# A change to a kernel

A Trainium2 kernel in Tile for eight cores. Each change is traced through the code before it is run; then its result is given, and at the end why.

## The inputs

From the reference program:

~~~python
D_MODEL = 1024
BATCH = 1
SEQ = 512
DEPTH = 2
CHUNK = 64
EPS = 1e-6
HEAD_DIM = 64
H_A = D_MODEL // (2 * HEAD_DIM)
A_PREV_CHUNKS = 8
MAX_REL_DIST = 256
H_B = D_MODEL // (2 * HEAD_DIM)
H_B_KV = H_B // 4
B_WINDOW = 128
B_PREV_CHUNKS = B_WINDOW // CHUNK
ATTN_PROJ = 3 * H_A * HEAD_DIM + H_B * HEAD_DIM + 2 * H_B_KV * HEAD_DIM
D_INNER = 2 * D_MODEL
SSM_HEAD_DIM = 64
SSM_HEADS = D_INNER // SSM_HEAD_DIM
SSM_GROUPS = 4
SSM_STATE = 128
SSM_CONV = 4
SSD_CHUNK = 64
SSM_CONV_CH = D_INNER + 2 * SSM_GROUPS * SSM_STATE
SSM_PROJ = D_INNER + SSM_CONV_CH + SSM_HEADS
D_FF = ((8 * D_MODEL // 3 + 127) // 128) * 128
FFN_CONV = 3
kernel_name = "chunk_causal_hybrid_attn_ssd_convffn"
_drawn_inputs = setup_float32
def setup_float32(seed: int = 0) -> dict:
    key = jax.random.key(0)
    ks = jax.random.split(key, 24)
    n_even, n_odd = (DEPTH + 1) // 2, DEPTH // 2
    nrm = lambda k, shape, scale: jax.random.normal(k, shape, jnp.float32) * scale
    dt0 = jnp.exp(jax.random.uniform(ks[15], (n_odd, SSM_HEADS), jnp.float32,
                                     np.log(1e-3), np.log(1e-1)))
    return {
        "x": nrm(ks[0], (BATCH, SEQ, D_MODEL), 1.0),
        "norm_mix": 1.0 + nrm(ks[1], (DEPTH, D_MODEL), 0.05),
        "norm_ffn": 1.0 + nrm(ks[2], (DEPTH, D_MODEL), 0.05),
        "attn_w_in": nrm(ks[3], (n_even, D_MODEL, ATTN_PROJ), D_MODEL ** -0.5),
        "attn_w_out": nrm(ks[4], (n_even, (H_A + H_B) * HEAD_DIM, D_MODEL), ((H_A + H_B) * HEAD_DIM) ** -0.5),
        "relpos_table": nrm(ks[5], (n_even, H_A, 2 * MAX_REL_DIST + 1), 0.2),
        "q_norm_a": 1.0 + nrm(ks[6], (n_even, HEAD_DIM), 0.05),
        "k_norm_a": 1.0 + nrm(ks[7], (n_even, HEAD_DIM), 0.05),
        "q_norm_b": 1.0 + nrm(ks[8], (n_even, HEAD_DIM), 0.05),
        "k_norm_b": 1.0 + nrm(ks[9], (n_even, HEAD_DIM), 0.05),
        "sinks": nrm(ks[10], (n_even, H_B), 0.5),
        "ssm_w_in": nrm(ks[11], (n_odd, D_MODEL, SSM_PROJ), D_MODEL ** -0.5),
        "ssm_conv_w": nrm(ks[12], (n_odd, SSM_CONV, SSM_CONV_CH), SSM_CONV ** -0.5),
        "ssm_conv_b": nrm(ks[13], (n_odd, SSM_CONV_CH), 0.02),
        "ssm_dt_bias": dt0 + jnp.log(-jnp.expm1(-dt0)),
        "ssm_a_log": jnp.log(jax.random.uniform(ks[14], (n_odd, SSM_HEADS), jnp.float32, 1.0, 16.0)),
        "ssm_d": 1.0 + nrm(ks[16], (n_odd, SSM_HEADS), 0.1),
        "ssm_norm": 1.0 + nrm(ks[17], (n_odd, D_INNER), 0.05),
        "ssm_w_out": nrm(ks[18], (n_odd, D_INNER, D_MODEL), D_INNER ** -0.5),
        "ffn_w_in": nrm(ks[19], (DEPTH, D_MODEL, 2 * D_FF), D_MODEL ** -0.5),
        "ffn_conv_w": nrm(ks[20], (DEPTH, FFN_CONV, D_FF), FFN_CONV ** -0.5),
        "ffn_conv_b": nrm(ks[21], (DEPTH, D_FF), 0.02),
        "ffn_w_out": nrm(ks[22], (DEPTH, D_FF, D_MODEL), D_FF ** -0.5),
    }
def setup_float32(seed=0):
    import zlib
    import numpy as np
    out = dict(_drawn_inputs(seed))
    spreads = {}
    factors = {'q_norm_a': 8.0,
     'k_norm_a': 8.0,
     'q_norm_b': 5.695,
     'k_norm_b': 4.854,
     'sinks': 3.01,
     'ssm_conv_b': 2.855,
     'ffn_conv_b': 3.706,
     'relpos_table': 3.413}
    for name, (base, spread) in spreads.items():
        noise = np.random.default_rng([zlib.crc32(name.encode()), seed]).standard_normal(out[name].shape)
        drawn = base * np.exp(spread * noise) if base else spread * noise
        out[name] = __import__('jax').numpy.asarray(drawn.astype(out[name].dtype))
    for name, factor in factors.items():
        out[name] = (out[name] * factor).astype(out[name].dtype)
    return out
def setup_inputs():
    return {k: jnp.asarray(v).astype(jnp.bfloat16) for k, v in setup_float32(0).items()}
~~~

## The kernel

This version passes the check below.

~~~python
import numpy as np
import ml_dtypes
from concourse import mybir
import concourse.bass as bass
AX = ("core_a", "core_b", "hbm")
F32 = mybir.dt.float32
FR_ = mybir.dt.float32r
BF = mybir.dt.bfloat16
AF = mybir.ActivationFunctionType
OP = mybir.AluOpType
NEG = -1.0e30
EPS = 1e-6
G8 = [list(range(8))]
S = 512
NB = 2
T = S // NB
NT = T // 128
def input_shard_spec():
    return {
        "attn_w_out": (None, None, AX),
        "relpos_table": (None, AX, None),
        "sinks": (None, AX),
        "ssm_dt_bias": (None, AX),
        "ssm_a_log": (None, AX),
        "ssm_d": (None, AX),
        "ssm_w_out": (None, None, AX),
        "ffn_w_out": (None, None, AX),
    }
def _consts():
    bf = ml_dtypes.bfloat16
    ident = np.eye(128, dtype=np.float32)
    flip = ident[::-1].copy()
    kl = np.arange(128)[:, None]
    c = np.arange(256)[None, :]
    arel = np.abs(c - kl).astype(np.float32)
    mb = np.zeros((128, 256), np.float32)
    mb[64:, 0:64] = NEG
    mb[:64, 192:256] = NEG
    triu = np.where(np.arange(128)[None, :] >= kl, 1.0, 0.0).astype(np.float32)
    gt = (np.arange(128)[None, :] < kl).astype(np.float32)
    blk = np.zeros((128, 128), np.float32)
    blk[:64, :64] = 1.0 / 64
    blk[64:, 64:] = 1.0 / 64
    ones = np.ones((128, 128), np.float32)
    cb = np.concatenate([ident, flip, arel, mb, triu, gt, blk, ones, ones / 128], axis=1).astype(bf)
    cf = np.concatenate([ident, ident[:, 0:1]], axis=1).astype(np.float32)
    slopes = (2.0 ** (-np.arange(1, 9, dtype=np.float32))).reshape(8, 1).astype(np.float32)
    return cb, cf, slopes
def kernel(tc, ins, outs):
    nc = tc.nc
    out = outs[0]
    PE, V, A, GP, SP = nc.tensor, nc.vector, nc.scalar, nc.gpsimd, nc.sync
    pid = SP.partition_id()
    pid4 = pid // 4
    pid2 = pid // 2
    cbn, cfn, sln = _consts()
    cb_d = nc.inline_tensor(cbn, name="cb_d")
    cf_d = nc.inline_tensor(cfn, name="cf_d")
    sl_d = nc.inline_tensor(sln, name="sl_d")
    ext_d = nc.dram_tensor("ext_d", [640], BF)
    A.preload_act_table_set("natural_log_exp_and_others")
    import contextlib
    st = contextlib.ExitStack()
    with st:
        W = st.enter_context(tc.sbuf_pool(name="wts", bufs=1))
        ps = st.enter_context(tc.psum_pool(name="ps", bufs=8))
        wk = st.enter_context(tc.sbuf_pool(name="wk", bufs=2))
        def pt(shape, dt=F32, name="ps"):
            return ps.tile(shape, dt, tag="ps", name=name)
        def mm(o, l, r, start, stop, **kw):
            return PE.matmul(o, l, r, start=start, stop=stop, **kw)
        xin = wk.tile([128, 4, 1024], BF, name="xin", tag="aall")
        xsrc = ins["x"][0].rearrange("(t p) d -> p t d", p=128)
        cb = W.tile([128, 1408], BF, name="cb")
        PR = W.tile([128, 128], BF, name="PR")
        wa = W.tile([128, 8, 384], BF, name="wa")
        awi = ins["attn_w_in"]
        A.dma_start(out=cb[:], in_=cb_d[:, :])
        GP.dma_start(out=PR[0:16, :], in_=ins["norm_mix"].rearrange("l (k p) -> (l k) p", p=128))
        for r, nm, c0 in ((64, "q_norm_a", 0), (64, "q_norm_b", 64), (65, "k_norm_a", 0), (65, "k_norm_b", 64)):
            A.dma_start(out=PR[r:r + 1, c0:c0 + 64], in_=ins[nm][0:1, :])
        GP.dma_start(out=PR[16:32, :], in_=ins["norm_ffn"].rearrange("l (k p) -> (l k) p", p=128))
        GP.dma_start(out=PR[32:48, :], in_=ins["ssm_norm"].rearrange("l (k p) -> (l k) p", p=128))
        SP.dma_start(out=xin[:, 0, :], in_=xsrc[:, 0, :])
        cw = ins["ssm_conv_w"]
        for j, off in enumerate([pid * 64, 1536 + pid * 64, 512 + pid * 64, 2048 + pid4 * 64, 1024 + pid * 64, 2176 + pid4 * 64]):
            SP.dma_start(out=wa[:, :, j * 64:(j + 1) * 64],
                         in_=awi[0, :, bass.ds(off, 64)].rearrange("(k p) c -> p k c", p=128))
            if j in (0, 2, 4):
                SP.dma_start(out=xin[:, j // 2 + 1, :], in_=xsrc[:, j // 2 + 1, :])
        for tap in range(4):
            SP.dma_start(out=PR[48 + 2 * tap:50 + 2 * tap, :], in_=cw[0, tap, bass.ds(pid * 256, 256)].rearrange("(j p) -> j p", p=128))
        SP.dma_start(out=PR[56:60, :], in_=cw[0, :, bass.ds(2048 + pid2 * 128, 128)])
        SP.dma_start(out=PR[60:64, :], in_=cw[0, :, bass.ds(2560 + pid2 * 128, 128)])
        scb = ins["ssm_conv_b"]
        SP.dma_start(out=PR[66:68, :], in_=scb[0, bass.ds(pid * 256, 256)].rearrange("(j p) -> j p", p=128))
        SP.dma_start(out=PR[68:69, :], in_=scb[0:1, bass.ds(2048 + pid2 * 128, 128)])
        SP.dma_start(out=PR[69:70, :], in_=scb[0:1, bass.ds(2560 + pid2 * 128, 128)])
        tab = ins["relpos_table"]
        ext = W.tile([1, 640], BF, name="ext")
        GP.dma_start(out=ext[:, 0:385], in_=tab[0, 0:1, 128:513])
        V.tensor_copy(ext[:, 385:640], ext[:, 384:385].to_broadcast([1, 255]))
        GP.dma_start(out=ext_d[:].unsqueeze(0), in_=ext[:])
        bk = W.tile([128, 512], BF, name="bk")
        toe = bass.AP(ext_d[:].tensor, 1, [[1, 128], [1, 512]])
        GP.dma_start(out=bk[:], in_=toe)
        cf = W.tile([128, 129], F32, name="cf")
        GP.dma_start(out=cf[:], in_=cf_d[:, :])
        snk = W.tile([1, 2], BF, name="snk")
        GP.dma_start(out=snk[:, 0:1], in_=ins["sinks"][0:1, 0:1])
        slp = W.tile([1, 1], F32, name="slp")
        SP.dma_start(out=slp[:], in_=sl_d[bass.ds(pid, 1), :])
        xo = W.tile([128, 4, 128], BF, name="xo")
        SP.dma_start(out=xo[:], in_=ins["x"][0, :, bass.ds(pid * 128, 128)].rearrange("(t p) d -> p t d", p=128))
        wo = W.tile([128, 8, 128], BF, name="wo")
        awo = ins["attn_w_out"]
        SP.dma_start(out=wo[0:64], in_=awo[0, 0:512, :].rearrange("(r p) c -> p r c", p=64))
        SP.dma_start(out=wo[64:128], in_=awo[0, 512:1024, :].rearrange("(r p) c -> p r c", p=64))
        wf = [W.tile([128, 8, 736], BF, name=f"wf{l}") for l in range(2)]
        w2 = [W.tile([128, 8, 3, 128], BF, name=f"w2{l}") for l in range(2)]
        FR = W.tile([8, 354], BF, name="FR")
        fin_, fcw, fcb, fwo = ins["ffn_w_in"], ins["ffn_conv_w"], ins["ffn_conv_b"], ins["ffn_w_out"]
        V.memset(FR[:], 0.0)
        for l in range(2):
            GP.memset(wf[l][:, :, 704:736], 0.0)
            GP.memset(w2[l][96:128], 0.0)
        def load_ffn(l):
            for j in range(2):
                SP.dma_start(out=wf[l][:, :, j * 352:(j + 1) * 352],
                             in_=fin_[l, :, bass.ds(pid * 352 + j * 2816, 352)].rearrange("(k p) c -> p k c", p=128))
            if l == 0:
                SP.dma_start(out=FR[0:6, 0:352], in_=fcw[:, :, bass.ds(pid * 352, 352)].rearrange("l t c -> (l t) c"))
                SP.dma_start(out=FR[6:8, 0:352], in_=fcb[:, bass.ds(pid * 352, 352)])
            src = fwo[l].rearrange("(r q) c -> r q c", r=8)
            SP.dma_start(out=w2[l][:117], in_=src[:, 0:351, :].rearrange("r (p m) c -> p r m c", m=3))
            SP.dma_start(out=w2[l][117:118, :, 0, :], in_=src[:, 351:352, :].rearrange("r p c -> p r c"))
        load_ffn(0)
        ws = W.tile([128, 8, 772], BF, name="ws")
        swi = ins["ssm_w_in"]
        o = 0
        for off, n in ((pid * 256, 256), (2048 + pid * 256, 256), (4096 + pid2 * 128, 128), (4608 + pid2 * 128, 128), (5120 + pid * 4, 4)):
            SP.dma_start(out=ws[:, :, o:o + n], in_=swi[0, :, bass.ds(off, n)].rearrange("(k p) c -> p k c", p=128))
            o += n
        hr = W.tile([1, 3, 4], BF, name="hr")
        for j, nm in enumerate(("ssm_dt_bias", "ssm_a_log", "ssm_d")):
            GP.dma_start(out=hr[:, j, :], in_=ins[nm][0:1, :])
        wso = W.tile([128, 16, 128], BF, name="wso")
        SP.dma_start(out=wso[:], in_=ins["ssm_w_out"][0].rearrange("(k p) c -> p k c", p=128))
        load_ffn(1)
        ident, flip = cb[:, 0:128], cb[:, 128:256]
        arel, maskb, triu, gtm = cb[:, 256:512], cb[:, 512:768], cb[:, 768:896], cb[:, 896:1024]
        blk, ones, ones128 = cb[:, 1024:1152], cb[:, 1152:1280], cb[:, 1280:1408]
        identf, e0 = cf[:, 0:128], cf[:, 128:129]
        pP = pt([128, 128], BF)
        PE.transpose(pP[:, 0:70], PR[0:70, :], ident[0:70, 0:70])
        prm = W.tile([128, 70], F32, name="prm")
        V.tensor_copy(prm[:], pP[:, 0:70])
        g0 = prm[:, 0:8]
        wq = W.tile([128, 1], F32, name="wq")
        V.tensor_scalar(out=wq[:], in0=prm[:, 64:65], scalar1=0.125, scalar2=None, op0=OP.mult)
        wkk = prm[:, 65:66]
        pP2 = pt([128, 4])
        mm(pP2[:, 0:1], ones[0:1, :], snk[:, 0:1], True, True)
        onesf = W.tile([1, 128], F32, name="onesf")
        V.memset(onesf[:], 1.0)
        mm(pP2[:, 1:2], onesf[:], slp[:], True, True)
        ss = W.tile([128, 2], F32, name="ss")
        V.tensor_copy(ss[:], pP2[:, 0:2])
        sinkc = ss[:, 0:1]
        nslope = W.tile([128, 1], F32, name="nslope")
        V.tensor_scalar(out=nslope[:], in0=ss[:, 1:2], scalar1=-1.0, scalar2=None, op0=OP.mult)
        bB = W.tile([128, 256], BF, name="bB")
        V.scalar_tensor_tensor(out=bB[:], in0=arel, scalar=nslope[:], in1=maskb, op0=OP.mult, op1=OP.add)
        V.memset(bk[0:64, 0:64], NEG)
        epsc = W.tile([128, 1], F32, name="epsc")
        V.memset(epsc[:], EPS)
        onec = W.tile([128, 1], F32, name="onec")
        V.memset(onec[:], 1.0)
        def rsq(o_, i_, scale):
            p = o_.shape[0]
            A.activation(o_, i_, AF.Ln, bias=epsc[0:p], scale=scale)
            A.activation(o_, o_, AF.Exp, scale=-0.5)
        xT = wk.tile([128, 8, S], BF, name="xT", tag="aall")
        x0 = W.tile([128, S], F32, name="x0")
        whi = wk.tile([128, 8, 256], BF, name="whi", tag="gat", bufs=3)
        wlo = wk.tile([128, 8, 256], BF, name="wlo", tag="gat", bufs=3)
        for k in range(8):
            V.tensor_scalar(out=whi[:, k, :], in0=wa[:, k, 0:256], scalar1=prm[:, k:k + 1], scalar2=None, op0=OP.mult)
            V.scalar_tensor_tensor(out=wlo[:, k, :], in0=wa[:, k, 0:256], scalar=prm[:, k:k + 1], in1=whi[:, k, :], op0=OP.mult, op1=OP.subtract)
            V.tensor_scalar(out=wa[:, k, 256:384], in0=wa[:, k, 256:384], scalar1=prm[:, k:k + 1], scalar2=None, op0=OP.mult)
        for t in range(4):
            pX = pt([128, 8, 128], BF)
            for k in range(8):
                PE.transpose(pX[:, k, :], xin[:, t, k * 128:(k + 1) * 128], ident)
            if t % 2 == 0:
                A.activation(xT[:, :, t * 128:(t + 1) * 128], pX[:], AF.Copy)
            else:
                V.tensor_copy(xT[:, :, t * 128:(t + 1) * 128], pX[:])
        pX = pt([128, 4, 128], BF)
        for t in range(4):
            PE.transpose(pX[:, t, :], xo[:, t, :], ident)
        A.activation(x0[:], pX[:].rearrange("p a b -> p (a b)"), AF.Copy)
        qn = W.tile([128, 2, S], FR_, name="qn")
        zc = W.tile([128, 1], F32, name="zc")
        V.memset(zc[:], 0.0)
        V.tensor_copy(qn[64:128, 0, :], zc[64:128].to_broadcast([64, S]))
        V.tensor_copy(qn[0:64, 1, :], zc[0:64].to_broadcast([64, S]))
        kn = W.tile([128, S], FR_, name="kn")
        vT = W.tile([128, 4, 128], BF, name="vT")
        xres1 = W.tile([128, S], F32, name="xres1")
        xres = [xres1, x0, xres1]
        def collect(dst, src, pat, b):
            with tc.collective(replica_groups=G8, shared_outs=[dst], sems=1, stream=f"b{b}") as cc:
                (recv,) = cc.sems
                inc = cc.remote_dma_broadcast_einops(dst, src, remote_sem=recv, repeat=pat)
                cc.wait_inc(recv, inc, acquire=[dst])
        def attn_core(b):
            t0 = b * T
            tsl = slice(t0, t0 + T)
            rs, xsq = rstd_of(xT[:, :, tsl], True)
            pqk = pt([128, 2, T])
            for m in range(2):
                for k in range(8):
                    mm(pqk[:, m, :], whi[:, k, m * 128:(m + 1) * 128], xT[:, k, tsl], k == 0, False)
                    mm(pqk[:, m, :], wlo[:, k, m * 128:(m + 1) * 128], xT[:, k, tsl], False, k == 7)
            pv = pt([128, NT + 1, 128])
            for i in range(NT):
                for k in range(8):
                    mm(pv[:, i, :], xT[:, k, t0 + i * 128:t0 + (i + 1) * 128], wa[:, k, 256:384], k == 0, k == 7)
            for i in range(NT):
                for k in range(8):
                    mm(pv[:, NT, i:i + 1], xsq[:, k, i * 128:(i + 1) * 128], ones[:, 0:1], k == 0, k == 7)
            rsc = wk.tile([128, NT], F32, name="rsc")
            rsq(rsc[:], pv[:, NT, 0:NT], 1.0 / 1024)
            V.tensor_tensor(out=vT[:, b * NT:(b + 1) * NT, :], in0=pv[:, 0:NT, :], in1=rsc[:].unsqueeze(2).to_broadcast([128, NT, 128]), op=OP.mult)
            qk = wk.tile([128, 2, T], F32, name="qk", tag="f2", bufs=4)
            V.tensor_tensor(out=qk[:], in0=pqk[:], in1=rs[:].unsqueeze(1).to_broadcast([128, 2, T]), op=OP.mult)
            sqk = wk.tile([128, 2, T], BF, name="sqk")
            A.activation(sqk[:], qk[:], AF.Square)
            pms = pt([128, 2, T])
            mm(pms[:].rearrange("p a b -> p (a b)"), blk, sqk[:].rearrange("p a b -> p (a b)"), True, True)
            rqk = wk.tile([128, 2, T], F32, name="rqk", tag="f2", bufs=4)
            rsq(rqk[:], pms[:], 1.0)
            for h, P in enumerate((slice(0, 64), slice(64, 128))):
                V.scalar_tensor_tensor(out=qn[P, h, tsl], in0=qk[P, 0, :], scalar=wq[P], in1=rqk[P, 0, :], op0=OP.mult, op1=OP.mult)
            V.scalar_tensor_tensor(out=kn[:, tsl], in0=qk[:, 1, :], scalar=wkk, in1=rqk[:, 1, :], op0=OP.mult, op1=OP.mult)
            i0, i1 = b * NT, (b + 1) * NT - 1
            HA, HB = slice(0, 64), slice(64, 128)
            dgA = wk.tile([128, T], BF, name="dgA")
            dgB = wk.tile([128, T], BF, name="dgB")
            for i in range(i0, i1 + 1):
                io = (i - i0) * 128
                n = (i + 1) * 128
                pm = pt([128, 512])
                mm(pm[:, :n], qn[:, 0, i * 128:(i + 1) * 128], kn[:, 0:n], True, False)
                for j in range(i + 1):
                    D = i - j
                    mm(pm[:, j * 128:(j + 1) * 128], bk[:, D * 128:(D + 1) * 128], flip, False, j == i)
                mx = wk.tile([128, 1], F32, name="mx", bufs=4)
                V.reduce_max(mx[:], pm[:, :n], axis=mybir.AxisListType.X)
                V.tensor_scalar(out=dgA[:, io:io + 128], in0=ident, scalar1=mx[:], scalar2=-1.0, op0=OP.mult, op1=OP.mult)
                j0 = max(i - 1, 0)
                n = (i - j0 + 1) * 128
                pm2 = pt([128, 256])
                mm(pm2[:, :n], qn[:, 1, i * 128:(i + 1) * 128], kn[:, j0 * 128:(i + 1) * 128], True, False)
                for j in range(j0, i + 1):
                    D = i - j
                    mm(pm2[:, (j - j0) * 128:(j - j0 + 1) * 128], bB[:, D * 128:(D + 1) * 128], ident, False, j == i)
                mx2 = wk.tile([128, 1], F32, name="mx2", bufs=4)
                V.reduce_max(mx2[:], pm2[:, :n], axis=mybir.AxisListType.X)
                V.tensor_scalar(out=mx2[:], in0=mx2[:], scalar1=sinkc, scalar2=None, op0=OP.max)
                V.tensor_scalar(out=dgB[:, io:io + 128], in0=ident, scalar1=mx2[:], scalar2=-1.0, op0=OP.mult, op1=OP.mult)
            pA = wk.tile([128, 4, T], BF, name="pA")
            pB = wk.tile([128, NT + 1, T], BF, name="pB")
            def scores(j, ilo, ihi, H, bias, bl, dg, dst):
                n = (ihi - ilo + 1) * 128
                q0 = (ilo - i0) * 128
                pS = pt([128, T])
                D = ilo - j
                mm(pS[:, :n], kn[:, j * 128:(j + 1) * 128], qn[:, H, ilo * 128:(ihi + 1) * 128], True, False)
                mm(pS[:, :n], bl, bias[:, D * 128:D * 128 + n], False, False)
                mm(pS[:, :n], ones, dg[:, q0:q0 + n], False, True)
                A.activation(dst[:, q0:q0 + n], pS[:, :n], AF.Exp)
            for j in range(i1 + 1):
                scores(j, max(j, i0), i1, 0, bk, flip, dgA, pA[:, j, :])
            for j in range(max(i0 - 1, 0), i1 + 1):
                scores(j, max(j, i0), min(j + 1, i1), 1, bB, ident, dgB, pB[:, j - i0 + 1, :])
            pes = pt([128, T])
            mm(pes[:], ones, dgB[:], True, True)
            es = wk.tile([128, T], BF, name="es")
            A.activation(es[:], pes[:], AF.Exp, bias=sinkc)
            po = pt([128, 2, T])
            pd = pt([128, 2, T])
            for i in range(i0, i1 + 1):
                q = slice((i - i0) * 128, (i - i0 + 1) * 128)
                j0 = max(i - 1, 0)
                for j in range(i + 1):
                    mm(po[:, 0, q], vT[:, j, :], pA[:, j, q], j == 0, j == i)
                for j in range(j0, i + 1):
                    mm(po[:, 1, q], vT[:, j, :], pB[:, j - i0 + 1, q], j == j0, j == i)
                for j in range(i + 1):
                    mm(pd[:, 0, q], ones, pA[:, j, q], j == 0, j == i)
                for j in range(j0, i + 1):
                    mm(pd[:, 1, q], ones, pB[:, j - i0 + 1, q], j == j0, False)
                mm(pd[:, 1, q], ones128, es[:, q], False, True)
            rec = wk.tile([128, 2, T], F32, name="rec", tag="f2", bufs=4)
            A.activation(rec[:], pd[:], AF.Ln)
            A.activation(rec[:], rec[:], AF.Exp, scale=-1.0)
            ob = wk.tile([128, T], BF, name="ob", tag="xb")
            V.tensor_tensor(out=ob[HA], in0=po[HA, 0, :], in1=rec[HA, 0, :], op=OP.mult)
            V.tensor_tensor(out=ob[HB], in0=po[HB, 1, :], in1=rec[HB, 1, :], op=OP.mult)
            oall = wk.tile([128, 8, T], BF, name="oall", tag="gat", bufs=3)
            collect(oall[:], ob[:], "R p f -> S p R f", b)
            return oall
        def residual(b, psum, prev, nxt):
            tsl = slice(b * T, (b + 1) * T)
            xb = wk.tile([128, T], BF, name="xb")
            V.tensor_tensor(out=xb[:], in0=psum, in1=prev[:, tsl], op=OP.add)
            V.tensor_tensor(out=nxt[:, tsl], in0=psum, in1=prev[:, tsl], op=OP.add)
            xall = wk.tile([128, 8, T], BF, name="xall", tag="gat", bufs=3)
            collect(xall[:], xb[:], "R p f -> S p R f", b)
            return xall
        def attn_out(b, oall):
            p = pt([128, T])
            for r in range(8):
                mm(p[:], wo[:, r, :], oall[:, r, :], r == 0, r == 7)
            return residual(b, p[:], x0, xres[0])
        def rstd_of(xall, both=False):
            xsq = wk.tile([128, 8, T], BF, name="xsq")
            V.tensor_tensor(out=xsq[:, 0:4, :], in0=xall[:, 0:4, :], in1=xall[:, 0:4, :], op=OP.mult)
            A.activation(xsq[:, 4:8, :], xall[:, 4:8, :], AF.Square)
            p = pt([128, T])
            for k in range(8):
                mm(p[:], ones, xsq[:, k, :], k == 0, k == 7)
            rs = wk.tile([128, T], F32, name="rs")
            rsq(rs[:], p[:], 1.0 / 1024)
            return (rs, xsq) if both else rs
        def fold(w, n, gcol):
            for k in range(8):
                V.tensor_scalar(out=w[:, k, 0:n], in0=w[:, k, 0:n], scalar1=prm[:, gcol + k:gcol + k + 1], scalar2=None, op0=OP.mult)
        fw = W.tile([118, 3, 8], F32, name="fw")
        dgF = [W.tile([118, 3, 4, 118], BF, name=f"dgF{l}") for l in range(2)]
        def prep_ffn(l):
            if l == 0:
                pf = pt([118, 3, 8], BF)
                for m in range(3):
                    PE.transpose(pf[:, m, :], FR[0:8, m:m + 352:3], ident[0:8, 0:8])
                V.tensor_copy(fw[:], pf[:])
            fold(wf[l], 704, 16 + 8 * l)
            for m in range(3):
                for tap in range(4):
                    c = 3 * l + tap if tap < 3 else 6 + l
                    V.tensor_scalar(out=dgF[l][:, m, tap, :], in0=ident[0:118, 0:118], scalar1=fw[:, m, c:c + 1], scalar2=0.5, op0=OP.mult, op1=OP.mult)
        gb_ = W.tile([118, 3, S + 2], BF, name="gbuf")
        gbuf = [gb_, gb_]
        GP.memset(gb_[:, :, 0:2], 0.0)
        def ffn_in(l, b, xall):
            t0 = b * T
            rs = rstd_of(xall)
            banks = [pt([118, 2, T]) for _ in range(3)]
            order = [("g", 0), ("g", 1), ("g", 2), ("u", 2), ("u", 0), ("u", 1)]
            for idx, (kind, m) in enumerate(order):
                dst = banks[idx // 2][:, idx % 2, :]
                base = m if kind == "g" else 352 + m
                for k in range(8):
                    mm(dst, wf[l][:, k, base:base + 352:3], xall[:, k, :], k == 0, k == 7)
            rb = rs[0:118].unsqueeze(1)
            V.tensor_tensor(out=gbuf[l][:, 0:2, 2 + t0:2 + t0 + T], in0=banks[0][:], in1=rb.to_broadcast([118, 2, T]), op=OP.mult)
            V.tensor_tensor(out=gbuf[l][:, 2:3, 2 + t0:2 + t0 + T], in0=banks[1][:, 0:1, :], in1=rb, op=OP.mult)
            up = wk.tile([118, 3, T], BF, name="up")
            V.tensor_tensor(out=up[:, 2:3, :], in0=banks[1][:, 1:2, :], in1=rb, op=OP.mult)
            V.tensor_tensor(out=up[:, 0:2, :], in0=banks[2][:], in1=rb.to_broadcast([118, 2, T]), op=OP.mult)
            pc = [pt([118, 2, T]), pt([118, 1, T])]
            act = wk.tile([118, 3, T], BF, name="act")
            for m in range(3):
                d = pc[m // 2][:, m % 2, :]
                for tap in range(3):
                    mm(d, dgF[l][:, m, tap, :], gbuf[l][:, m, t0 + tap:t0 + tap + T], tap == 0, False)
                mm(d, dgF[l][:, m, 3, :], onesT[0:118, :], False, True)
            for h, (m0, m1) in enumerate(((0, 2), (2, 3))):
                n = m1 - m0
                e = wk.tile([118, 2, T], F32, name="e", tag="f2", bufs=4)
                A.activation(e[:, 0:n], pc[h][:], AF.Tanh)
                tt = wk.tile([118, 2, T], F32, name="tt", tag="f2", bufs=4)
                V.tensor_tensor(out=tt[:, 0:n], in0=pc[h][:], in1=up[:, m0:m1], op=OP.mult)
                V.scalar_tensor_tensor(out=act[:, m0:m1], in0=e[:, 0:n], scalar=1.0, in1=tt[:, 0:n], op0=OP.add, op1=OP.mult)
            aall = wk.tile([118, 8, 3 * T], BF, name="aall")
            collect(aall[:], act[:].rearrange("p m t -> p (m t)"), "R p f -> S p R f", b)
            return aall[:].rearrange("p r (m t) -> p r m t", m=3)
        onesT = W.tile([128, T], BF, name="onesT")
        V.memset(onesT[:], 1.0)
        def ffn_out(b, aall, prev, nxt):
            p = pt([128, T])
            for r in range(8):
                for m in range(3):
                    mm(p[:], w2[0][0:118, r, m, :], aall[:, r, m, :], r + m == 0, r == 7 and m == 2)
            return residual(b, p[:], prev, nxt)
        xbuf = W.tile([128, 4, S + 3], BF, name="xbuf")
        GP.memset(xbuf[:, :, 0:3], 0.0)
        state = W.tile([128, 4, 64], F32, name="state")
        dgS = W.tile([128, 4, 5, 128], BF, name="dgS")
        dgD = W.tile([128, 2, 128], BF, name="dgD")
        hb = W.tile([128, 3, 4], F32, name="hb")
        def prep_ssm():
            fold(ws, 772, 8)
            for m in range(4):
                for tap in range(5):
                    col = 66 + m if tap == 4 else ((48 + 2 * tap + m) if m < 2 else (56 + tap if m == 2 else 60 + tap))
                    V.tensor_scalar(out=dgS[:, m, tap, :], in0=ident, scalar1=prm[:, col:col + 1], scalar2=0.5, op0=OP.mult, op1=OP.mult)
            ph = pt([128, 12])
            mm(ph[:], ones[0:1, :], hr[:].rearrange("p j h -> p (j h)"), True, True)
            V.tensor_copy(hb[:].rearrange("p j h -> p (j h)"), ph[:])
            A.activation(hb[:, 1, :], hb[:, 1, :], AF.Exp)
            V.tensor_scalar(out=hb[:, 1, :], in0=hb[:, 1, :], scalar1=-1.0, scalar2=None, op0=OP.mult)
            for t in range(2):
                for u in range(2):
                    P = slice(64 * u, 64 * u + 64)
                    V.tensor_scalar(out=dgD[P, t, :], in0=ident[P], scalar1=hb[P, 2, 2 * t + u:2 * t + u + 1], scalar2=None, op0=OP.mult)
            V.tensor_tensor(out=wso[:], in0=wso[:], in1=prm[:, 32:48].unsqueeze(2).to_broadcast([128, 16, 128]), op=OP.mult)
        def ssm_core(b, xall):
            t0 = b * T
            rs = rstd_of(xall)
            rb2 = rs[:].unsqueeze(1).to_broadcast([128, 2, T])
            pdt = pt([128, NT, 16])
            for c in range(NT):
                cs = slice(c * 128, (c + 1) * 128)
                for k in range(8):
                    mm(pdt[:, c, 0:4], xall[:, k, cs], ws[:, k, 768:772], k == 0, k == 7)
            for c in range(NT):
                cs = slice(c * 128, (c + 1) * 128)
                mm(pdt[:, c, 8:9], rs[:, cs], e0, True, True)
            rsc = wk.tile([128, NT], F32, name="rsc")
            V.tensor_copy(rsc[:], pdt[:, :, 8])
            bx = [pt([128, 2, T]) for _ in range(2)]
            for idx in range(4):
                for k in range(8):
                    mm(bx[idx // 2][:, idx % 2, :], ws[:, k, 256 + idx * 128:384 + idx * 128], xall[:, k, :], k == 0, k == 7)
            for h in range(2):
                V.tensor_tensor(out=xbuf[:, 2 * h:2 * h + 2, 3 + t0:3 + t0 + T], in0=bx[h][:], in1=rb2, op=OP.mult)
            u = wk.tile([128, NT, 4], F32, name="u")
            V.tensor_tensor(out=u[:], in0=pdt[:, :, 0:4], in1=rsc[:].unsqueeze(2).to_broadcast([128, NT, 4]), op=OP.mult)
            V.tensor_tensor(out=u[:], in0=u[:], in1=hb[:, 0, :].unsqueeze(1).to_broadcast([128, NT, 4]), op=OP.add)
            na = wk.tile([128, NT, 4], F32, name="na")
            V.scalar_tensor_tensor(out=na[:], in0=u[:], scalar=-1.0, in1=u[:], op0=OP.mult, op1=OP.min)
            A.activation(na[:], na[:], AF.Exp)
            A.activation(na[:], na[:], AF.Ln, bias=onec[:])
            dt = wk.tile([128, NT, 4], F32, name="dt")
            V.scalar_tensor_tensor(out=dt[:], in0=u[:], scalar=0.0, in1=na[:], op0=OP.max, op1=OP.add)
            dA = wk.tile([128, NT, 4], F32, name="dA")
            V.tensor_tensor(out=dA[:], in0=dt[:], in1=hb[:, 1, :].unsqueeze(1).to_broadcast([128, NT, 4]), op=OP.mult)
            dAb = wk.tile([128, NT, 4], BF, name="dAb")
            V.tensor_copy(dAb[:], dA[:])
            pw = pt([128, NT, 4])
            mm(pw[:].rearrange("p c h -> p (c h)"), gtm, dAb[:].rearrange("p c h -> p (c h)"), True, True)
            wx = wk.tile([128, NT, 4], F32, name="wx")
            A.activation(wx[:], pw[:], AF.Exp)
            dec, eb, ebl = {}, {}, {}
            for c in range(NT):
                cc = b * NT + c
                R = wk.tile([128, 4, 128], BF, name="R")
                for h in range(4):
                    V.tensor_scalar(out=R[:, h, :], in0=triu, scalar1=dA[:, c, h:h + 1], scalar2=None, op0=OP.mult)
                Rf = R[:].rearrange("p h l -> p (h l)")
                pseg = pt([128, 4, 128])
                mm(pseg[:].rearrange("p h l -> p (h l)"), gtm, Rf, True, True)
                dec[c] = wk.tile([128, 4, 128], BF, name="dec")
                A.activation(dec[c][:], pseg[:], AF.Exp)
                if cc > 0:
                    pac = pt([128, 4, 128])
                    mm(pac[:].rearrange("p h l -> p (h l)"), ones, Rf, True, True)
                    eb[c] = wk.tile([128, 4, 128], BF, name="eb")
                    A.activation(eb[c][:], pac[:], AF.Exp)
                    ebl[c] = wk.tile([128, 4], F32, name="ebl")
                    A.activation(ebl[c][:], pac[:, :, 127], AF.Exp)
            cv = [pt([128, 2, T]) for _ in range(2)]
            xa = wk.tile([128, 4, T], BF, name="xa")
            for m in (2, 3, 0, 1):
                d = cv[m // 2][:, m % 2, :]
                for tap in range(4):
                    mm(d, dgS[:, m, tap, :], xbuf[:, m, t0 + tap:t0 + tap + T], tap == 0, False)
                mm(d, dgS[:, m, 4, :], onesT[:], False, True)
            for h in (1, 0):
                th = wk.tile([128, 2, T], F32, name="th", tag="f2", bufs=4)
                A.activation(th[:], cv[h][:], AF.Tanh)
                V.scalar_tensor_tensor(out=xa[:, 2 * h:2 * h + 2, :], in0=th[:], scalar=1.0, in1=cv[h][:], op0=OP.add, op1=OP.mult)
            bz = pt([128, 2, T])
            for idx in range(2):
                for k in range(8):
                    mm(bz[:, idx, :], ws[:, k, idx * 128:(idx + 1) * 128], xall[:, k, :], k == 0, k == 7)
            z = wk.tile([128, 2, T], F32, name="z", tag="f2", bufs=4)
            V.tensor_tensor(out=z[:], in0=bz[:], in1=rb2, op=OP.mult)
            sz = wk.tile([128, 2, T], F32, name="sz", tag="f2", bufs=4)
            A.activation(sz[:], z[:], AF.Tanh, scale=0.5)
            V.scalar_tensor_tensor(out=sz[:], in0=sz[:], scalar=1.0, in1=z[:], op0=OP.add, op1=OP.mult)
            py = pt([128, 2, T])
            for c in range(NT):
                cc = b * NT + c
                cs = slice(c * 128, (c + 1) * 128)
                pcb = pt([128, 128])
                mm(pcb[:], xa[:, 2, cs], xa[:, 3, cs], True, True)
                cbm = wk.tile([128, 128], BF, name="cbm")
                V.tensor_tensor(out=cbm[:], in0=pcb[:], in1=triu, op=OP.mult)
                Gm = wk.tile([128, 4, 128], BF, name="Gm")
                V.tensor_tensor(out=Gm[:], in0=dec[c][:], in1=cbm[:].unsqueeze(1).to_broadcast([128, 4, 128]), op=OP.mult)
                if cc > 0:
                    ce = wk.tile([128, 4, 128], BF, name="ce")
                    V.tensor_tensor(out=ce[:], in0=eb[c][:], in1=xa[:, 3:4, cs].to_broadcast([128, 4, 128]), op=OP.mult)
                pT = pt([128, 3, 128], BF)
                for q, m in enumerate((0, 1, 2)):
                    PE.transpose(pT[:, q, :], xa[:, m, cs], ident)
                bt = wk.tile([128, 128], BF, name="bt")
                A.activation(bt[:], pT[:, 2, :], AF.Copy)
                xd = wk.tile([128, 4, 64], BF, name="xd")
                V.tensor_tensor(out=xd[:], in0=pT[:, 0:2, :].rearrange("p a (h q) -> p (a h) q", h=2), in1=dt[:, c, :].unsqueeze(2).to_broadcast([128, 4, 64]), op=OP.mult)
                if cc > 0:
                    sbf = wk.tile([128, 4, 64], BF, name="sbf")
                    A.activation(sbf[:], state[:], AF.Copy)
                for h in range(4):
                    dst = py[(h % 2) * 64:(h % 2) * 64 + 64, h // 2, cs]
                    mm(dst, xd[:, h, :], Gm[:, h, :], True, False, skip_group_check=True)
                    if cc > 0:
                        mm(dst, sbf[:, h, :], ce[:, h, :], False, False, skip_group_check=True)
                    mm(dst, dgD[:, h // 2, (h % 2) * 64:(h % 2) * 64 + 64], xa[:, h // 2, cs], False, True, skip_group_check=True)
                if cc < 3:
                    xw = wk.tile([128, 4, 64], BF, name="xw")
                    V.tensor_tensor(out=xw[:], in0=xd[:], in1=wx[:, c, :].unsqueeze(2).to_broadcast([128, 4, 64]), op=OP.mult)
                    pst = pt([128, 256])
                    mm(pst[:], bt[:], xw[:].rearrange("p a b -> p (a b)"), True, True)
                    pstv = pst[:].rearrange("p (a b) -> p a b", a=4)
                    if cc == 0:
                        V.tensor_copy(state[:], pstv)
                    else:
                        V.tensor_tensor(out=state[:], in0=state[:], in1=ebl[c][:].unsqueeze(2).to_broadcast([128, 4, 64]), op=OP.mult)
                        V.tensor_tensor(out=state[:], in0=state[:], in1=pstv, op=OP.add)
            yb = wk.tile([128, 2, T], BF, name="yb", tag="sqk")
            V.scalar_tensor_tensor(out=yb[:], in0=py[:], scalar=0.5, in1=sz[:], op0=OP.mult, op1=OP.mult)
            yall = wk.tile([128, 8, 2 * T], BF, name="yall", tag="aall")
            collect(yall[:], yb[:].rearrange("p a b -> p (a b)"), "R p f -> S p R f", b)
            return yall
        def ssm_out(b, yall):
            tsl = slice(b * T, (b + 1) * T)
            yv = yall[:].rearrange("p r (m t) -> p (r m) t", m=2)
            ysq0 = wk.tile([128, 8, T], BF, name="ysq0", tag="xsq")
            ysq1 = wk.tile([128, 8, T], BF, name="ysq1", tag="xsq")
            V.tensor_tensor(out=ysq0[:], in0=yv[:, 0:8, :], in1=yv[:, 0:8, :], op=OP.mult)
            A.activation(ysq1[:], yv[:, 8:16, :], AF.Square)
            pn = [pt([128, 2, T]) for _ in range(2)]
            pg = [pt([128, 2, T]) for _ in range(2)]
            for g in range(4):
                for q in range(4):
                    mm(pg[g // 2][:, g % 2, :], wso[:, 4 * g + q, :], yv[:, 4 * g + q, :], q == 0, q == 3)
            rg = wk.tile([128, 4, T], F32, name="rg", bufs=1)
            for g in range(4):
                for q in range(4):
                    mm(pn[g // 2][:, g % 2, :], ones, (ysq0 if g < 2 else ysq1)[:, (4 * g + q) % 8, :], q == 0, q == 3)
            for h in range(2):
                rsq(rg[:, 2 * h:2 * h + 2, :], pn[h][:], 1.0 / 512)
                V.tensor_tensor(out=rg[:, 2 * h:2 * h + 2, :], in0=rg[:, 2 * h:2 * h + 2, :], in1=pg[h][:], op=OP.mult)
            V.tensor_tensor(out=rg[:, 0:2, :], in0=rg[:, 0:2, :], in1=rg[:, 2:4, :], op=OP.add)
            V.tensor_tensor(out=rg[:, 0, :], in0=rg[:, 0, :], in1=rg[:, 1, :], op=OP.add)
            return residual(b, rg[:, 0, :], xres[1], xres[2])
        def final(b, aall):
            t0 = b * T
            fo = wk.tile([128, NT, 128], BF, name="fo")
            p = pt([128, NT, 128])
            for i in range(NT):
                q = slice(i * 128, (i + 1) * 128)
                for r in range(8):
                    for m in range(3):
                        mm(p[:, i, :], aall[:, r, m, q], w2[1][0:118, r, m, :], r + m == 0, False)
                mm(p[:, i, :], xres[2][:, t0 + i * 128:t0 + (i + 1) * 128], identf, False, True)
            V.tensor_copy(fo[:], p[:])
            fall = wk.tile([128, 8, NT * 128], BF, name="fall", tag="gat", bufs=3)
            collect(fall[:], fo[:].rearrange("p a b -> p (a b)"), "R p f -> S p R f", b)
            for i in range(NT):
                SP.dma_start(out=out[0, t0 + i * 128:t0 + (i + 1) * 128, :].rearrange("p (r f) -> p r f", r=8),
                             in_=fall[:, :, i * 128:(i + 1) * 128])
        B = range(NB)
        o_ = {b: attn_core(b) for b in B}
        prep_ffn(0)
        x_ = {b: attn_out(b, o_[b]) for b in B}
        a_ = {b: ffn_in(0, b, x_[b]) for b in B}
        prep_ssm()
        x_ = {b: ffn_out(b, a_[b], xres[0], xres[1]) for b in B}
        y_ = {b: ssm_core(b, x_[b]) for b in B}
        prep_ffn(1)
        x_ = {b: ssm_out(b, y_[b]) for b in B}
        a_ = {b: ffn_in(1, b, x_[b]) for b in B}
        for b in B:
            final(b, a_[b])
~~~

## The check

Each version is built for the chip and then run in the instruction-level simulator with its race detector on. The run must end, and the outputs must be finite and agree with the reference within bounds. A version can fail by a data race, a semaphore race, a deadlock, NaN or inf, wrong values, a read of memory that it has not written, or a refusal by the build. The simulator fills memory that was never written with NaN and refuses most reads of bytes that still belong to an earlier tile. Tile gives a tile its slot at its first write; tiles of one tag take their slots in the order in which the code first writes them, while other ready work may be reordered; a deadlock over slots is found when the kernel is built.

## Change 1, to the kernel above

~~~diff
--- before.py
+++ after.py
@@ -217,7 +217,7 @@
         def attn_core(b):
             t0 = b * T
             tsl = slice(t0, t0 + T)
-            rs, xsq = rstd_of(xT[:, :, tsl], True)
+            rs, xsq = rstd_rows(xT[:, :, tsl])
             pqk = pt([128, 2, T])
             for m in range(2):
                 for k in range(8):
@@ -230,7 +230,7 @@
             for i in range(NT):
                 for k in range(8):
                     mm(pv[:, NT, i:i + 1], xsq[:, k, i * 128:(i + 1) * 128], ones[:, 0:1], k == 0, k == 7)
-            rsc = wk.tile([128, NT], F32, name="rsc")
+            rsc = wk.tile([128, NT], F32, name="rsca")
             rsq(rsc[:], pv[:, NT, 0:NT], 1.0 / 1024)
             V.tensor_tensor(out=vT[:, b * NT:(b + 1) * NT, :], in0=pv[:, 0:NT, :], in1=rsc[:].unsqueeze(2).to_broadcast([128, NT, 128]), op=OP.mult)
             qk = wk.tile([128, 2, T], F32, name="qk", tag="f2", bufs=4)
@@ -325,16 +325,43 @@
             for r in range(8):
                 mm(p[:], wo[:, r, :], oall[:, r, :], r == 0, r == 7)
             return residual(b, p[:], x0, xres[0])
-        def rstd_of(xall, both=False):
+        def squares(xall):
             xsq = wk.tile([128, 8, T], BF, name="xsq")
             V.tensor_tensor(out=xsq[:, 0:4, :], in0=xall[:, 0:4, :], in1=xall[:, 0:4, :], op=OP.mult)
             A.activation(xsq[:, 4:8, :], xall[:, 4:8, :], AF.Square)
+            return xsq
+        def rstd_rows(xall):
+            xsq = squares(xall)
             p = pt([128, T])
             for k in range(8):
                 mm(p[:], ones, xsq[:, k, :], k == 0, k == 7)
             rs = wk.tile([128, T], F32, name="rs")
             rsq(rs[:], p[:], 1.0 / 1024)
-            return (rs, xsq) if both else rs
+            return rs, xsq
+        mhalf = W.tile([128, 1], F32, name="mhalf")
+        V.memset(mhalf[:], -0.5)
+        onesr = W.tile([128, 128], FR_, name="onesr")
+        identr = W.tile([128, 128], FR_, name="identr")
+        V.tensor_copy(onesr[:], ones)
+        V.tensor_copy(identr[:], identf)
+        def rstd_of(xall):
+            xsq = squares(xall)
+            pc = pt([128, NT])
+            for i in range(NT):
+                for k in range(8):
+                    mm(pc[:, i:i + 1], xsq[:, k, i * 128:(i + 1) * 128], ones[:, 0:1], k == 0, k == 7)
+            ms = wk.tile([128, NT], F32, name="ms")
+            V.tensor_scalar(out=ms[:], in0=pc[:], scalar1=1.0 / 1024, scalar2=EPS, op0=OP.mult, op1=OP.add)
+            rsc = wk.tile([128, NT], F32, name="rsc")
+            GP.tensor_tensor(out=rsc[:], in0=ms[:], in1=mhalf[:].to_broadcast([128, NT]), op=OP.pow)
+            dg = wk.tile([128, NT, 128], FR_, name="dg")
+            for i in range(NT):
+                V.tensor_scalar(out=dg[:, i, :], in0=identf, scalar1=rsc[:, i:i + 1], scalar2=None, op0=OP.mult)
+            pr = pt([128, T])
+            mm(pr[:], onesr[:], dg[:].rearrange("p i t -> p (i t)"), True, True)
+            rs = wk.tile([128, T], F32, name="rs")
+            A.activation(rs[:], pr[:], AF.Copy)
+            return rs, rsc
         def fold(w, n, gcol):
             for k in range(8):
                 V.tensor_scalar(out=w[:, k, 0:n], in0=w[:, k, 0:n], scalar1=prm[:, gcol + k:gcol + k + 1], scalar2=None, op0=OP.mult)
@@ -356,7 +383,7 @@
         GP.memset(gb_[:, :, 0:2], 0.0)
         def ffn_in(l, b, xall):
             t0 = b * T
-            rs = rstd_of(xall)
+            rs, rsc = rstd_of(xall)
             banks = [pt([118, 2, T]) for _ in range(3)]
             order = [("g", 0), ("g", 1), ("g", 2), ("u", 2), ("u", 0), ("u", 1)]
             for idx, (kind, m) in enumerate(order):
@@ -419,18 +446,13 @@
             V.tensor_tensor(out=wso[:], in0=wso[:], in1=prm[:, 32:48].unsqueeze(2).to_broadcast([128, 16, 128]), op=OP.mult)
         def ssm_core(b, xall):
             t0 = b * T
-            rs = rstd_of(xall)
+            rs, rsc = rstd_of(xall)
             rb2 = rs[:].unsqueeze(1).to_broadcast([128, 2, T])
             pdt = pt([128, NT, 16])
             for c in range(NT):
                 cs = slice(c * 128, (c + 1) * 128)
                 for k in range(8):
                     mm(pdt[:, c, 0:4], xall[:, k, cs], ws[:, k, 768:772], k == 0, k == 7)
-            for c in range(NT):
-                cs = slice(c * 128, (c + 1) * 128)
-                mm(pdt[:, c, 8:9], rs[:, cs], e0, True, True)
-            rsc = wk.tile([128, NT], F32, name="rsc")
-            V.tensor_copy(rsc[:], pdt[:, :, 8])
             bx = [pt([128, 2, T]) for _ in range(2)]
             for idx in range(4):
                 for k in range(8):
@@ -532,33 +554,38 @@
                     else:
                         V.tensor_tensor(out=state[:], in0=state[:], in1=ebl[c][:].unsqueeze(2).to_broadcast([128, 4, 64]), op=OP.mult)
                         V.tensor_tensor(out=state[:], in0=state[:], in1=pstv, op=OP.add)
-            yb = wk.tile([128, 2, T], BF, name="yb", tag="sqk")
-            V.scalar_tensor_tensor(out=yb[:], in0=py[:], scalar=0.5, in1=sz[:], op0=OP.mult, op1=OP.mult)
-            yall = wk.tile([128, 8, 2 * T], BF, name="yall", tag="aall")
-            collect(yall[:], yb[:].rearrange("p a b -> p (a b)"), "R p f -> S p R f", b)
+            yf = wk.tile([128, T + NT], F32, name="yf")
+            yb = yf[:, 0:T].bitcast(BF).rearrange("p (a b) -> p a b", a=2)
+            V.scalar_tensor_tensor(out=yb, in0=py[:], scalar=0.5, in1=sz[:], op0=OP.mult, op1=OP.mult)
+            ysq = wk.tile([128, 2, T], BF, name="ysq", tag="sqk")
+            A.activation(ysq[:], yb, AF.Square)
+            pq = pt([128, NT])
+            for i in range(NT):
+                for m in range(2):
+                    mm(pq[:, i:i + 1], ysq[:, m, i * 128:(i + 1) * 128], ones[:, 0:1], m == 0, m == 1)
+            V.tensor_copy(yf[:, T:T + NT], pq[:])
+            yall = wk.tile([128, 8, T + NT], F32, name="yall", tag="aall")
+            collect(yall[:].bitcast(BF), yf[:].bitcast(BF), "R p f -> S p R f", b)
             return yall
         def ssm_out(b, yall):
-            tsl = slice(b * T, (b + 1) * T)
-            yv = yall[:].rearrange("p r (m t) -> p (r m) t", m=2)
-            ysq0 = wk.tile([128, 8, T], BF, name="ysq0", tag="xsq")
-            ysq1 = wk.tile([128, 8, T], BF, name="ysq1", tag="xsq")
-            V.tensor_tensor(out=ysq0[:], in0=yv[:, 0:8, :], in1=yv[:, 0:8, :], op=OP.mult)
-            A.activation(ysq1[:], yv[:, 8:16, :], AF.Square)
-            pn = [pt([128, 2, T]) for _ in range(2)]
-            pg = [pt([128, 2, T]) for _ in range(2)]
-            for g in range(4):
-                for q in range(4):
-                    mm(pg[g // 2][:, g % 2, :], wso[:, 4 * g + q, :], yv[:, 4 * g + q, :], q == 0, q == 3)
-            rg = wk.tile([128, 4, T], F32, name="rg", bufs=1)
-            for g in range(4):
-                for q in range(4):
-                    mm(pn[g // 2][:, g % 2, :], ones, (ysq0 if g < 2 else ysq1)[:, (4 * g + q) % 8, :], q == 0, q == 3)
-            for h in range(2):
-                rsq(rg[:, 2 * h:2 * h + 2, :], pn[h][:], 1.0 / 512)
-                V.tensor_tensor(out=rg[:, 2 * h:2 * h + 2, :], in0=rg[:, 2 * h:2 * h + 2, :], in1=pg[h][:], op=OP.mult)
-            V.tensor_tensor(out=rg[:, 0:2, :], in0=rg[:, 0:2, :], in1=rg[:, 2:4, :], op=OP.add)
-            V.tensor_tensor(out=rg[:, 0, :], in0=rg[:, 0, :], in1=rg[:, 1, :], op=OP.add)
-            return residual(b, rg[:, 0, :], xres[1], xres[2])
+            yv = yall[:, :, 0:T].bitcast(BF).rearrange("p r (m t) -> p r m t", m=2)
+            sq = wk.tile([128, 4, NT], F32, name="sq")
+            V.tensor_tensor(out=sq[:], in0=yall[:, 0::2, T:T + NT], in1=yall[:, 1::2, T:T + NT], op=OP.add)
+            V.tensor_scalar(out=sq[:], in0=sq[:], scalar1=1.0 / 512, scalar2=EPS, op0=OP.mult, op1=OP.add)
+            rg = wk.tile([128, 4, NT], F32, name="rg")
+            GP.tensor_tensor(out=rg[:], in0=sq[:], in1=mhalf[:].unsqueeze(1).to_broadcast([128, 4, NT]), op=OP.pow)
+            po = pt([128, NT, 128])
+            for i in range(NT):
+                cs = slice(i * 128, (i + 1) * 128)
+                pg = pt([128, 4, 128])
+                for g in range(4):
+                    for q in range(4):
+                        mm(pg[:, g, :], yv[:, 2 * g + q // 2, q % 2, cs], wso[:, 4 * g + q, :], q == 0, q == 3)
+                sg = wk.tile([128, 4, 128], FR_, name="sg")
+                V.tensor_tensor(out=sg[:], in0=pg[:], in1=rg[:, :, i].unsqueeze(2).to_broadcast([128, 4, 128]), op=OP.mult)
+                for g in range(4):
+                    mm(po[:, i, :], sg[:, g, :], identr[:], g == 0, g == 3)
+            return residual(b, po[:].rearrange("p i t -> p (i t)"), xres[1], xres[2])
         def final(b, aall):
             t0 = b * T
             fo = wk.tile([128, NT, 128], BF, name="fo")
~~~

### Trace

1. Hunks in diff order.
 - `attn_core` calls `rstd_rows`; its `rsc` tile is renamed, so its default tag changes from `rsc`.
 - `rstd_of` is split into `squares`, `rstd_rows` (old arithmetic) and a new `rstd_of`. New constants are `mhalf`, `onesr`, `identr`; new tags are `ms`, `dg`; new PSUM tiles are `pc`, `pr`.
 - `ffn_in` and `ssm_core` unpack `rs, rsc`; `ssm_core` loses the `e0` matmuls and the copy from `pdt[:, :, 8]`.
 - The `ssm_core` tail has `yf` [128,258] F32 with a BF view `yb`, `ysq` on tag `sqk`, `pq`, and `yall` [128,8,258] F32 on tag `aall`, broadcast through BF views.
 - `ssm_out` now applies the group scale with tokens on partitions, then transposes by matmul into `po`.

2. Names and order of definition. `attn_core` stands above `rstd_rows`, but its first call is at `o_ = {b: attn_core(b) ...}`, after every definition. `mhalf`, `onesr` and `identr` are written before that call too; `ones` and `identf` are slices of `cb` and `cf`, both loaded by DMA. `tsl` leaves `ssm_out` and nothing there uses it now. The name `pc` in `ffn_in` is another scope. `rstd_of` has exactly two callers, and both unpack a pair.

3. New `rstd_of`, trip i=0. `xsq[:, k, 0:128]` is stationary, [128 channels, 128 tokens]; `ones[:, 0:1]` is moving. Column 0 of `pc` receives sum x² per token over k=0..7. Trip i=1 starts with k==0 in the same bank and clears that bank's bits. Does that hurt column 0? Its group ended at k==7 and the Trainium skill's PSUM page says bits, not data, are cleared. Column 0 survives.

4. Power on GpSimd. `ms` and `mhalf` are SBUF and `rsc` is SBUF, so the ban on PSUM for GpSimd is respected: `pc` is first evacuated by `V.tensor_scalar`, which also forms x/1024+EPS > 0. Raising it to -0.5 equals the former Exp(-0.5 Ln). Shapes [128,2] and broadcast [128,1] agree. The Trainium skill does not say which ALU ops the Pool tensor_tensor takes; nothing printed excludes pow. The vector readers of `rsc` get Tile's semaphore.

5. Spreading back to rows. `dg[:, i, t]` = ident·rsc, written whole for i=0 and 1, dtype FR_. `mm(pr, onesr, dg)` has K=128, N=256, and both operands are FR_. Output [m, i*128+t] = rsc[t, i] on every partition, which is the old layout of `rs`. FR_ operands are written by vector instructions, as `qn` and `kn` are. `rs` is F32 [128,256], fully written by the ACT copy.

6. `ssm_core` dt path. Formerly `rsc[t,c]` was taken from row 0 of `rs` by an `e0` matmul; now `rsc[t,c]` is the direct value for token c*128+t. Column 8 of `pdt` is no longer written; is it still read? Only `pdt[:, :, 0:4]` is read. The `rsc` tag has two slots; each ssm tile is last read by the computation of `u`, early in its own call, so no later tile waits on something behind it.

7. Payload. `yf[:, 0:256]` as BF gives 512 elements, viewed [128,2,256]; `py` and `sz` match. `yf[:, 256:258]` is filled by the copy of `pq`. All 258 words are written before the broadcast. For i=0, `pq[:,0]` adds `ysq[:,0,0:128]` and `ysq[:,1,0:128]`: 256 local channels per token. The sent view is 516 BF elements, and the receiver is [128,8,516] with the same slot size on each core. Can the low half of an F32 word look like a BF NaN? It can, but source and destination views have one dtype, so the transfer moves bytes; the arithmetic reads columns T..T+NT as F32. No printed line computes on that half as BF. A check on raw transfers would be an unseen behaviour; it remains a small risk.

8. `ssm_out` indices. The old code used block 4g+q of (r m), that is r=(4g+q)//2, m=(4g+q)%2. The new index is r=2g+q//2, m=q%2: for g=0,q=3 it gives r=1,m=1; for g=3,q=3 r=7,m=1, block 15. Equal. `yall[:, 0::2, 256:258]` + `[:, 1::2, ...]` gives cores 2g and 2g+1, 512 channels, hence 1/512. The old 0.5 factor is in `yb` for both numerator and norm, as before.

9. `pg[:, g, :]` is [tokens, out channels]: stationary `yv` [128 ch,128 tok], moving `wso` [128 ch,128 out]. Four groups fill one 2 KiB bank, each complete before the next start. `sg` scales by `rg[:, g, i]`, per token partition: correct axis. `mm(po, sg, identr)` gives sg transposed, [channels, tokens], summed over g=0..3. `po` holds 1 KiB, and i=1 starts after i=0 has stopped. `residual` reads one PSUM tensor plus SBUF `prev`, so the one-PSUM-input limit holds; its bf16 output goes to SBUF.

10. PSUM slots. By first write the order in `ssm_out` is pg0, po, pg1; `pg0` is released by the `sg` product without needing `po`. At most three are live per call, of eight. In `ssm_core`, `pq` follows `py`, whose release is the `yb` product, already ahead of `pq`. In `rstd_of`, `pc` and `pr` free in turn. No cycle appears.

11. SBUF space in bytes per partition. Summing the passing W pool gives about 101248 and `wk` about 99072, 200320 together. Growth: onesr 512, identr 512, dg 2048, yf 2112, sg 4096, small tiles about 288, less the old `rg` 4096: about 5472. Total 205792 against about 212,800. `yall` is 8256 in a slot of 12288. It fits by about 7 KB.

12. Precision. `dg`, `sg` and the identity pass through float32r once; results feed bf16 tiles and an F32 residual, a rounding no larger in kind than that already carried by `qn` and `kn`.

13. Weighing. No index, layout or ordering fault has been found. The riskiest access is the mixed-dtype `yall` with its byte-wise broadcast, closed by identical BF views on both sides and the F32 read of columns 256:258. Residual doubt lies with pow on GpSimd and with the bitcast views in the collective. The forecast is a pass.

Verdict before the run: it passes the check (chance of passing: 81 in 100).

### Result

The version produced NaN or inf.

~~~text
concourse.bass_interp.WorkerFailure: Worker process crashed during simulation: 2 (exit code 1), 4 (exit code 1), 5 (exit code 1), 6 (exit code 1)
Worker 2 raised bass_rust.NonfiniteError: yf_1338 has 1 nan elements, 0.0015140503875968993%
(The other workers' errors are in this exception's `raised`, and on stderr.)
~~~

## Trying a fix

Step 7 found and dismissed this fault. `yf_1338` is `yf`: one NaN in 0.0015140503875968993% is one of 128 × 516 = 66048 elements, the sent BF view, where the low half of an F32 sum reads as NaN. The transfer must carry both tiles as F32.

~~~diff
--- before.py
+++ after.py
@@ -566,5 +566,5 @@
             V.tensor_copy(yf[:, T:T + NT], pq[:])
             yall = wk.tile([128, 8, T + NT], F32, name="yall", tag="aall")
-            collect(yall[:].bitcast(BF), yf[:].bitcast(BF), "R p f -> S p R f", b)
+            collect(yall[:], yf[:], "R p f -> S p R f", b)
             return yall
         def ssm_out(b, yall):
~~~

As F32, a packed pair takes its exponent from its upper bf16, which is finite, and the two sum columns are real finite F32 values, so no sent word is NaN or inf. The bytes, 258 words per row, and all slots stay the same. The new risk is that no other broadcast here sends F32. Faults hidden so far may lie in `ssm_out`: the mixed views and the second pow. A pass is likely. Chance of passing: 84 in 100.

The patched version passed the check.

The run confirms that sending `yall` and `yf` as F32 passes; the patched version was not run on a chip. The patch only quiets the check: the program moves the same bytes and computes the same values. It gives up no overlap and no part of the change. "The transfer must carry both tiles as F32" is too strong: a view or packing without nonfinite elements would also do, such as sums sent as bf16 parts.

## Why change 1 failed

The rule comes from the message: a nonfinite element under the view's dtype is refused in this broadcast's source, even though the instruction only copies. Before the change `yb` and `yall` were BF tiles that held only computed bf16 values, so no element of the transfer was a mantissa half.

The DMA page of the Trainium skill names memcpy as the default and a cast where the dtypes differ.

On a chip this same-dtype copy would carry the bytes unchanged (not run), so only the checker objects.

The trace in hindsight. Step 7 reached the very place and answered "It can", then set it aside with "No printed line computes on that half as BF". It named a check on raw transfers, but only as "an unseen behaviour". The stated check fails a version for NaN or inf, and the sent view reads those halves as bf16.

The step also did not put a size on its "small risk". Each tile has 256 low halves. For evenly spread bits a bf16 NaN is 127 × 2 of 65536 patterns, about one in 258, so a hit is likely on each core and near certain over eight cores and the two token blocks of `NB = 2`.

Step 13 then named "identical BF views on both sides" as what closes the risk, although those views are what the check refuses. Its other doubt, `OP.pow` on GpSimd, also stands in the patched version, which passed, so it was not a failure.

The growth of 5472 bytes in step 11 and the block indices in step 8 recount correctly.

To carry over. When F32 values are packed beside bf16 data and sent through a bitcast view, check whether the view's dtype can read mantissa halves as NaN or inf, and count how many such halves each tile holds; the simulator judged this copy by its view.
